# A change to a kernel

A Trainium2 kernel in Tile. Each change is traced through the code before it is run; then its result is given, and at the end why.

## The inputs

From the reference program:

~~~python
D_MODEL = 2048
BATCH = 1
SEQ = 256
DEPTH = 1
POOL_WINDOWS = (2, 4, 8, 16)
POOL_GROUPS = 4
POOL_WIDTH = D_MODEL // 2
POOL_GROUP_DIM = POOL_WIDTH // POOL_GROUPS
GLA_HEADS = 4
GLA_KEY_DIM = D_MODEL // 2
GLA_VALUE_DIM = D_MODEL
GLA_HEAD_K = GLA_KEY_DIM // GLA_HEADS
GLA_HEAD_V = GLA_VALUE_DIM // GLA_HEADS
GLA_GATE_RANK = 16
GLA_GATE_TAU = 16.0
GLA_CHUNK = 64
D_FF = -(-8 * D_MODEL // (3 * 256)) * 256
N_BRANCHES = 2
EPS = 1e-6
IN_SIZES = (POOL_WIDTH, GLA_KEY_DIM, GLA_KEY_DIM, GLA_VALUE_DIM, GLA_GATE_RANK, GLA_VALUE_DIM, N_BRANCHES * D_MODEL)
D_IN = sum(IN_SIZES)
DEPTH_2 = 2
MEM_TOKENS = 256
ROPE_THETA = 10000.0
Q_BLOCK = 128
MLA_HEADS = D_MODEL // 256
QK_NOPE_DIM = 128
QK_ROPE_DIM = 64
QK_HEAD_DIM = QK_NOPE_DIM + QK_ROPE_DIM
V_HEAD_DIM = 128
Q_LORA_RANK = D_MODEL // 4
KV_LORA_RANK = D_MODEL // 8
MLA_WIDTH = MLA_HEADS * V_HEAD_DIM
CONV_WIDTH = D_MODEL // 4
CONV_K = 3
MEM_HEADS = 4
MEM_HEAD_DIM = D_MODEL // 16
def setup_inputs(seed=0):
    out = dict(first_inputs(seed))
    for name, value in second_inputs(seed + 1).items():
        if name != "x":
            out[name + "_2"] = value
    return out
def setup_inputs(seed=0):
    import zlib
    import numpy as np
    out = dict(_drawn_inputs(seed))
    spreads = {}
    factors = {'b_branch_gates': 8.0,
     'q_norm_g_2': 8.0,
     'kv_norm_g_2': 8.0,
     'mem_norm_g_2': 8.0,
     'post_norm_g_2': 3.627}
    for name, (base, spread) in spreads.items():
        noise = np.random.default_rng([zlib.crc32(name.encode()), seed]).standard_normal(out[name].shape)
        drawn = base * np.exp(spread * noise) if base else spread * noise
        out[name] = __import__('jax').numpy.asarray(drawn.astype(out[name].dtype))
    for name, factor in factors.items():
        out[name] = (out[name] * factor).astype(out[name].dtype)
    return out
~~~

## The kernel

This version passes the check below. Parts that the changes do not touch are left out, as marked.

~~~python
from contextlib import ExitStack
import numpy as np
import concourse.bacc as bacc
import concourse.bass as bass
import concourse.tile as tile
from concourse import mybir
from concourse.bass_utils import run_bass_kernel_spmd
F32 = mybir.dt.float32
F32R = mybir.dt.float32r
I32 = mybir.dt.int32
U8 = mybir.dt.uint8
AF = mybir.ActivationFunctionType
ALU = mybir.AluOpType
AX = mybir.AxisListType
P = 128
T = 256
D = 2048
EPS = 1e-6
FF = 5632
FF_PARTS = ((0, 16), (16, 16), (32, 12))
LEVELS = (1, 2, 4, 8, 16, 32, 64)
MASK_COLS = 128 + 64 * len(LEVELS)
MLA_SCALE = 192.0 ** -0.5
MEM_SCALE = 128.0 ** -0.5
GATE_ORDER = (4, 5, 6, 7, 0, 1, 2, 3)
CLOSING = ("wout", "fd2", "wo0", "wo1")
LOOK = 3
WARM = 12
PA, PB, PC = 3, 3, 3
GLA_GAP = 26
MLA_GAP = 2
SPLIT_BUFS = 5
RAW_BUFS = 3
SLOTS = 64
INV_FREQ = [float.fromhex(s) for s in (
# ... lines 36 to 42 left out
    "0x1.4b96c00000000p-12 0x1.f1502a0000000p-13 0x1.74eea60000000p-13 0x1.17a8e40000000p-13"
).split()]
def two_pi_pieces(count):
    from fractions import Fraction
    two_pi = 2 * Fraction(31415926535897932384626433832795028841971693993751, 10 ** 49)
    out, rest = [], two_pi
    for _ in range(count):
# ... lines 50 to 52 left out
        while Fraction(2) ** (e + 1) <= rest:
            e += 1
        unit = Fraction(2) ** (e - 11)
        piece = (rest // unit) * unit
        out.append(float(piece))
        rest -= piece
        if rest == 0:
            break
    return out
VECS = (
    [("mix_pre", 16), ("mix_post", 16), ("ffn_pre", 16), ("ffn_post", 16), ("b_gate", 8),
     ("pool_scale", 8), ("gla", 4), ("bg0", 16), ("bg1", 16)]
    + [(f"{n}{l}", w) for l in range(2) for n, w in
       (("pre", 16), ("post", 16), ("mem", 16), ("qn", 4), ("kvn", 2), ("cw0_", 4), ("cw1_", 4), ("cw2_", 4))]
)
VOFF = {}
_o = 0
for _n, _w in VECS:
    VOFF[_n] = (_o, _w)
    _o += _w
NVEC = _o
class Group:
    def __init__(self, name, kind, kt, width, n, host):
        self.name, self.kind, self.kt, self.width, self.n, self.host = name, kind, kt, width, n, host
        self.gk = next(g for g in ((8, 6, 4, 2) if kind == "T" else (4, 2)) if kt % g == 0)
        self.sk = 2 if kind == "N" else 3 if self.gk == 6 else min(4, self.gk)
        self.ng = kt // self.gk
def plan():
    g = []
    def T_(name, kt, n, host):
        g.append(Group(name, "T", kt, 256, n, host))
    def N_(name, kt, width, n, host):
        g.append(Group(name, "N", kt, width, n, host))
    win = lambda i: i["w_in"][0]
    gv = lambda i: np.concatenate([win(i)[:, 5120:5136], win(i)[:, 3072:5120]], axis=1)
    cut = lambda w, o, n: [w[:, o + 256 * c:o + 256 * c + 256] for c in range(n)]
    qk = lambda pair: (lambda i: [win(i)[:, o + 256 * h:o + 256 * h + 256] for h in (2 * pair, 2 * pair + 1) for o in (2048, 1024)])
    N_("gv0", 16, 416, 1, lambda i: [gv(i)[:, :416]])
    T_("qk0", 16, 4, qk(0))
# ... lines 92 to 127 left out
MIXED = ("conv", "conv", "conv", "uqr", "conv", "att", "conv", "att", "conv", "att", "qm", "att", "qm")
def granules():
# ... lines 130 to 132 left out
    def add(g, c):
        for q in range(g.ng):
            out.append(("w_" + g.name, c * g.ng + q, [(g, c, q * g.gk, g.gk, 0)]))
    def bundle(array, row, parts):
        off, items = 0, []
        for g, c in parts:
            items.append((g, c, 0, g.kt, off))
            off += g.kt * g.width
        out.append((array, row, items))
    for g in groups:
        base, l = g.name[:-1], g.name[-1]
        if base == "conv":
            count = {}
            for b in MIXED:
                c = count[b] = count.get(b, -1) + 1
                if b == "att":
                    bundle("w_att" + l, c, [(by_name[n + l], c) for n in ("uqn", "ukn", "ukv")])
                else:
                    add(by_name[b + l], c)
        elif g.name == "wpool":
            bundle("w_wpool", 0, [(g, c) for c in range(4)])
        elif base not in ("uqr", "qm", "uqn", "ukn", "ukv"):
            for c in range(MIXED.count("gate") if base == "gate" else 0, g.n):
                add(g, c)
    return out
def pack(group, inputs):
    out = []
    for w in group.host(inputs):
        w = w.reshape(group.ng, group.gk, P, group.width)
        out.append(w.transpose(0, 2, 1, 3).reshape(group.ng, P, group.gk * group.width))
    return np.concatenate(out, axis=0)
def host_arrays(inputs):
# ... lines 165 to 170 left out
    col = lambda v: v.reshape(-1, P).T
    src = {"mix_pre": f["norm_mix_pre"][0], "mix_post": f["norm_mix_post"][0], "ffn_pre": f["norm_ffn_pre"][0],
           "ffn_post": f["norm_ffn_post"][0], "b_gate": f["b_gate"][0], "pool_scale": f["pool_scale"][0],
           "gla": f["gla_norm"][0], "bg0": f["b_branch_gates"][0, 0], "bg1": f["b_branch_gates"][0, 1]}
    for l in range(2):
        src.update({f"pre{l}": f["pre_norm_g_2"][l], f"post{l}": f["post_norm_g_2"][l], f"mem{l}": f["mem_norm_g_2"][l],
                    f"qn{l}": f["q_norm_g_2"][l], f"kvn{l}": f["kv_norm_g_2"][l]})
        for j in range(3):
            src[f"cw{j}_{l}"] = f["conv_w_2"][l, j]
    arrays["vecs"] = np.ascontiguousarray(np.concatenate([col(src[n]) for n, _ in VECS], axis=1))
    fm = lambda a: np.ascontiguousarray(a[0].reshape(T, 8, 2, P).transpose(1, 3, 2, 0).reshape(8, P, 2 * T))
    arrays["xT"] = fm(f["x"])
    arrays["memT"] = fm(f["mem_2"])
    arrays["wgu"] = np.ascontiguousarray(f["w_gate_up"][0])
    arrays["pos"] = np.ascontiguousarray(f["positions_2"][0].reshape(2, P).T)
    arrays["c_ident"] = np.eye(P, dtype=np.float32)
    j, i = np.arange(P)[:, None], np.arange(P)[None, :]
    masks = [j == i]
    for s in LEVELS:
        up = np.arange(64) // s * 2 * s + s + np.arange(64) % s
        masks.append((j // (2 * s) == up[None] // (2 * s)) & (j // s % 2 == 0))
    arrays["c_masks"] = np.ascontiguousarray(np.concatenate(masks, axis=1).astype(np.float32))
    t = np.arange(T) + 1
    cnt = np.stack([1.0 / np.minimum(t, w) for w in (2, 4, 8, 16)]).astype(np.float32)
    arrays["c_count"] = np.ascontiguousarray(np.broadcast_to(cnt[:, None, None, :], (4, P, 2, T)).reshape(4, P, 2 * T))
    arrays["c_freq"] = np.ascontiguousarray(np.broadcast_to(np.array(INV_FREQ, np.float32)[None], (P, 32)))
    return arrays
def strided(ap, offset, dims):
    return bass.AP(tensor=ap.tensor, offset=ap.offset + offset, ap=[list(ap.ap[0])] + [list(d) for d in dims])
def v2(t):
    return t.rearrange("p (a t) -> p a t", t=T)
class Act:
    def __init__(self, k, name, n):
        self.t = [k.new(f"{name}{s}", F32R) for s in range(n)]
        self.ready = set()
    def both(self, kt):
        return self.t[kt]
    def hi(self, kt):
        return self.t[kt][:, :T]
    def lo(self, kt):
        return self.t[kt][:, T:]
class Kernel:
    def __init__(self, ctx, tc, ins, out):
        self.tc, self.nc, self.ins, self.out = tc, tc.nc, ins, out
        pool = lambda name, bufs, **kw: ctx.enter_context(tc.tile_pool(name=name, bufs=bufs, **kw))
        self.cp = pool("const", 1)
        self.sp = pool("small", 2)
        self.raw = pool("raw", RAW_BUFS)
        self.spl = pool("split", SPLIT_BUFS)
        self.slots = pool("slots", SLOTS)
        self.pm = pool("pmain", 2, space=bass.MemoryType.PSUM)
# ... lines 222 to 225 left out
    def _n(self, name):
        self.uid += 1
        return f"{name}_{self.uid}"
    def new(self, name, dt=F32):
        return self.slots.tile([P, 2 * T], dt, tag="slot", name=self._n(name))
    def aux(self, name="aux"):
        return self.pa.tile([P, 2, T], F32, tag="aux", name=self._n(name))
    def small(self, shape, tag, bufs=4, dt=F32):
        return self.sp.tile(shape, dt, tag=tag, bufs=bufs, name=self._n(tag))
    def vec(self, name, i):
        o = VOFF[name][0]
        return self.vecs[:, o + i:o + i + 1]
    def vecb(self, name, i, n):
        o = VOFF[name][0]
        return self.vecs[:, o + i:o + i + n].unsqueeze(2).to_broadcast([P, n, T])
    @staticmethod
    def tok(ap, n=2):
        return ap.unsqueeze(1).to_broadcast([P, n, T])
    def start(self, gen):
        self.gens.append(gen)
    def advance(self):
        for g in list(self.gens):
            try:
                next(g)
            except StopIteration:
                self.gens.remove(g)
    def need(self, key):
        n = 0
        while key not in self.S:
            n += 1
            assert n < 10000, key
            self.advance()
        return self.S[key]
    def wait(self, key):
        while key not in self.S:
            yield
        return self.S[key]
    def pause(self, n):
        for _ in range(n):
            yield
    def staggered(self, gens, gap):
        active, pending, n = [], list(gens), 0
        while active or pending:
            if pending and n % gap == 0:
                active.append(pending.pop(0))
            n += 1
            for g in list(active):
                try:
                    next(g)
                except StopIteration:
                    active.remove(g)
            yield
    def split(self, act, kt, src, scale=1.0):
        nc = self.nc
        nc.scalar.mul(act.hi(kt), src, scale)
        nc.vector.scalar_tensor_tensor(act.lo(kt), src, scale, act.hi(kt).bitcast(F32), ALU.mult, ALU.subtract)
        act.ready.add(kt)
    def rstd(self, acc, dim, key, urgent=False):
        nc = self.nc
        n = 2
        if not urgent:
            nc.vector.tensor_add(acc[:, :T], acc[:, :T], acc[:, T:2 * T])
            n = 1
            yield from self.pause(2)
        ps = self.aux("st")
        pv = ps[:, 0, 0:2]
        for i in range(2):
            for q in range(n):
                nc.tensor.matmul(pv[:, i:i + 1], acc[:, q * T + i * P:q * T + (i + 1) * P], self.ones[:, 0:1],
                                 start=(i == 0 and q == 0), stop=(q == n - 1), skip_group_check=True)
        ms = self.small([P, 2], "ms")
        nc.vector.tensor_scalar(ms, pv, 1.0 / dim, EPS, ALU.mult, ALU.add)
        rs = self.small([P, 2], "rs_" + key, 1)
        nc.gpsimd.tensor_tensor(rs, ms, self.mhalf, op=ALU.pow)
        dg = self.small([P, 2, P], "diag", 1)
        for i in range(2):
            nc.vector.tensor_scalar(dg[:, i], self.ident, rs[:, i:i + 1], None, ALU.mult)
        yield
        if not urgent:
            yield
        pb = self.aux("rb")
        nc.tensor.matmul(pb[:, 0], self.ones, dg.rearrange("p a b -> p (a b)"), start=True, stop=True)
        if urgent:
            return rs, pb[:, 0]
        rb = self.small([P, T], "rb_" + key, 1)
        nc.scalar.copy(rb, pb[:, 0])
        return rs, rb
    def build_stream(self):
        self.units = []
        self.granules = granules()
        self.loaded = {}
        made = {}
        for gi, (_, _, items) in enumerate(self.granules):
            for g, c, k0, n, off in items:
                ch = made.setdefault((g.name, c), {"g": g, "c": c, "ps": None})
                for k in range(0, n, g.sk):
                    at, m = off + k * g.width, g.sk * g.width
                    u = self.units[-1] if self.units else None
                    if u is None or u["gran"] != gi or u["m"] + m > 1024:
                        u = {"gran": gi, "off": at, "m": 0, "subs": [], "lastg": False}
                        self.units.append(u)
                    u["subs"].append({"ch": ch, "unit": u, "off": u["m"], "kt": k0 + k, "n": g.sk, "last": k0 + k + g.sk >= g.kt})
                    u["m"] += m
            self.units[-1]["lastg"] = True
    def load(self, gi, parts=1):
        if gi >= len(self.granules):
            return
        array, row, items = self.granules[gi]
        t = self.loaded[gi] = self.raw.tile([P, 2048], F32, tag="raw", name=self._n("raw"))
        g, _, _, n, off = items[-1]
        m = (off + n * g.width) // parts
        for q in range(parts):
            self.nc.sync.dma_start(t[:, q * m:(q + 1) * m], self.ins[array][row][:, q * m:(q + 1) * m])
    def do_split(self, i):
        u = self.units[i]
        m = u["m"]
        raw = self.loaded[u["gran"]][:, u["off"]:u["off"] + m]
        wh = u["wh"] = self.spl.tile([P, 1024], F32R, tag="wh", name=self._n("wh"))
        wl = u["wl"] = self.spl.tile([P, 1024], F32R, tag="wl", name=self._n("wl"))
        self.nc.scalar.copy(wh[:, :m], raw)
        self.nc.vector.tensor_sub(wl[:, :m], raw, wh[:, :m].bitcast(F32))
        if u["lastg"]:
            self.load(u["gran"] + RAW_BUFS)
    def do_mm(self, s):
        ch = s["ch"]
        g, c = ch["g"], ch["c"]
        mm = self.nc.tensor.matmul
        w = g.width
        if ch["ps"] is None:
            if g.kt < 8 and g.width == 256:
                ch["ps"] = self.aux("short")
            elif g.name in CLOSING and c == 7:
                ch["ps"] = [self.aux("close") for _ in range(2)]
            else:
                ch["ps"] = self.pm.tile([P, 1024], F32, tag="pm", name=self._n("pm"))
            ch["act"] = self.acts(g.name, c)
        ps, act, wh, wl = ch["ps"], ch["act"], s["unit"]["wh"], s["unit"]["wl"]
        closing = g.name in CLOSING and c == 7
        for kk in range(s["n"]):
            tries = 0
            while s["kt"] + kk not in act.ready:
                tries += 1
                assert tries < 1000, (g.name, s["kt"] + kk)
                self.advance()
        order = [(kk, j) for kk in range(s["n"]) for j in range(2)]
        if closing and s["last"]:
            order.sort(key=lambda a: a[1])
        for kk, j in order:
            kt = s["kt"] + kk
            st, en = kt == 0, kt == g.kt - 1
            o = s["off"] + kk * w
            if g.kt < 8 and w == 256:
                st, out = st and j == 0, ps[:, j]
                js = slice(j * P, (j + 1) * P)
                if g.kind == "N":
                    ops = [(act.hi(kt)[:, js], wh[:, o:o + w]), (act.hi(kt)[:, js], wl[:, o:o + w]), (act.lo(kt)[:, js], wh[:, o:o + w])]
                else:
                    h, l = wh[:, o + j * P:o + (j + 1) * P], wl[:, o + j * P:o + (j + 1) * P]
                    ops = [(h, act.hi(kt)), (h, act.lo(kt)), (l, act.hi(kt))]
# ... lines 385 to 387 left out
            if g.kind == "N":
                out = ps[:, 512 * j:512 * j + w]
                tk = slice(j * P, (j + 1) * P)
                mm(out, act.hi(kt)[:, tk], wh[:, o:o + w], start=st, stop=False)
                mm(out, act.hi(kt)[:, tk], wl[:, o:o + w], start=False, stop=False)
                mm(out, act.lo(kt)[:, tk], wh[:, o:o + w], start=False, stop=en)
                continue
            h, l = wh[:, o + j * P:o + (j + 1) * P], wl[:, o + j * P:o + (j + 1) * P]
            if closing:
                out = ps[j][:, 0]
                mm(out, h, act.hi(kt), start=st, stop=False)
                mm(out, h, act.lo(kt), start=False, stop=False)
                mm(out, l, act.hi(kt), start=False, stop=en)
            else:
                out = ps[:, 512 * j:512 * j + T]
                mm(ps[:, 512 * j:512 * j + 2 * T], h, act.both(kt), start=st, stop=en, skip_group_check=True)
                mm(out, l, act.hi(kt), start=False, stop=en, skip_group_check=True)
        if s["last"]:
            gen = getattr(self, "evac_" + g.name.rstrip("0123456789"))(g.name, c, ps)
            if gen is not None:
                self.start(gen)
            ch["ps"] = None
    def total(self, ps, rb=None, dst=None):
        nc = self.nc
        v = ps.rearrange("p (j x t) -> p j x t", x=2, t=T)
        t = v2(self.new("low"))
        nc.scalar.copy(t, v[:, :, 1])
        d = t if dst is None else dst
        nc.vector.tensor_add(d, v[:, :, 0], t)
        if rb is not None:
            nc.vector.tensor_mul(d, d, self.tok(rb))
        return d
    def run(self):
        self.build_stream()
        self.constants()
        n = len(self.units)
        self.begin()
        for i in range(n):
            if i + LOOK < n:
                self.do_split(i + LOOK)
            for s in self.units[i]["subs"]:
                self.do_mm(s)
            self.advance()
        while self.gens:
            self.advance()
    def constants(self):
        nc, cp, ins = self.nc, self.cp, self.ins
        self.ones = cp.tile([P, P], F32, name="ones")
        nc.gpsimd.memset(self.ones, 1.0)
        self.mhalf = cp.tile([P, 2], F32, name="mhalf")
        nc.gpsimd.memset(self.mhalf, -0.5)
        warm = self.small([P, 1], "warm", 1)
        nc.scalar.activation(warm, self.ones[:, 0:1], AF.Exp)
        ps = self.aux("warm")
        for _ in range(WARM):
            nc.tensor.matmul(ps[:, 0, :P], self.ones, self.ones, start=True, stop=True)
        self.vecs = cp.tile([P, NVEC], F32, name="vecs")
        xs = self.x = [self.new("x") for _ in range(8)]
        x = lambda s: nc.sync.dma_start(xs[s], ins["xT"][s])
        x(0)
        nc.sync.dma_start(self.vecs, ins["vecs"])
        self.load(0, 2)
        x(1)
        x(2)
        self.load(1)
        x(3)
        x(4)
        x(5)
        self.load(2)
        x(6)
        x(7)
        self.ident = cp.tile([P, P], F32, name="ident")
        nc.sync.dma_start(self.ident, ins["c_ident"])
        self.masks = cp.tile([P, MASK_COLS], U8, name="masks")
        for a in range(0, MASK_COLS, 288):
            mf = self.new("maskf")[:, :288]
            nc.sync.dma_start(mf, ins["c_masks"][:, a:a + 288])
            nc.gpsimd.tensor_copy(self.masks[:, a:a + 288], mf)
        self.wgu = [self.new("wgu")[:16] for _ in range(2)]
        for a in range(2):
            nc.sync.dma_start(self.wgu[a], ins["wgu"][:, 512 * a:512 * a + 512])
        self.freq = cp.tile([P, 32], F32, name="freq")
        nc.sync.dma_start(self.freq, ins["c_freq"])
        self.pos = cp.tile([P, 2], I32, name="pos")
        nc.sync.dma_start(self.pos, ins["pos"])
    def begin(self):
        nc, cp = self.nc, self.cp
        h = self.S["h_b1"] = Act(self, "h", 16)
        def pair(q):
            for kt in (2 * q, 2 * q + 1):
                self.split(h, kt, v2(self.x[kt // 2])[:, kt % 2], self.vec("mix_pre", kt))
        for q in range(LOOK):
            pair(q)
            self.do_split(q)
        def rest():
            for q in range(LOOK, 8):
                pair(q)
                yield
        self.start(rest())
        self.hbg = cp.tile([P, 32], F32, name="hbg")
        o = VOFF["bg0"][0]
        nc.vector.tensor_scalar(self.hbg, self.vecs[:, o:o + 32], 0.5, None, ALU.mult)
        self.hgla = cp.tile([P, 4], F32, name="hgla")
        o = VOFF["gla"][0]
        nc.vector.tensor_scalar(self.hgla, self.vecs[:, o:o + 4], 0.5, None, ALU.mult)
        self.start(self.stats_of(self.x, "b1", LOOK))
        self.start(self.rope_tables())
    def stats_of(self, tiles, key, delay=0):
        nc = self.nc
        eng = nc.vector if key == "b1" else nc.gpsimd
        acc = None
        yield from self.pause(delay)
        for s, t in enumerate(tiles):
            sq = self.new("sq")
            nc.scalar.activation(sq, t, AF.Square)
            if acc is None:
                acc = sq
            else:
                eng.tensor_add(acc, acc, sq)
            if s % 2:
                yield
        rs, rb = yield from self.rstd(acc, D, "h")
        self.S["rs_" + key], self.S["rb_" + key] = rs, rb
    def rope_tables(self):
        nc = self.nc
        yield from self.pause(10)
        pf = self.small([P, 2], "posf", 1)
        nc.vector.tensor_copy(pf, self.pos)
        ang = self.small([P, 2, 32], "ang", 1)
        nt = self.small([P, 2, 32], "angn", 1)
        for i in range(2):
            nc.vector.tensor_scalar(ang[:, i], self.freq, pf[:, i:i + 1], None, ALU.mult)
        magic = 12582912.0
        for e, count in ((24, 5), (12, 4), (0, 4)):
            unit = 2.0 ** e
            nc.vector.tensor_scalar(nt, ang, 1.0 / (2 * np.pi * unit), magic, ALU.mult, ALU.add)
            nc.vector.tensor_scalar(nt, nt, magic, None, ALU.subtract)
            for piece in two_pi_pieces(count):
                nc.vector.scalar_tensor_tensor(ang, nt, -piece * unit, ang, ALU.mult, ALU.add)
            yield
        nc.vector.tensor_scalar(ang, ang, 3.1415925, -3.1415925, ALU.min, ALU.max)
        sin = self.small([P, 2, 32], "sin", 1)
        cos = self.small([P, 2, 32], "cos", 1)
        nc.scalar.activation(nt, ang, AF.Abs)
        nc.scalar.activation(sin, ang, AF.Sin)
        nc.scalar.activation(cos, nt, AF.Sin, bias=float(np.pi / 2), scale=-1.0)
        self.S["rope"] = (sin, cos)
    def acts(self, name, c):
        base = name.rstrip("0123456789")
        if base in ("gv", "p", "qk", "ga", "r", "gb"):
            return self.S["h_b1"]
        if base == "wpool":
            return self.need(("d", c))
        if base in ("bra", "brb", "wout"):
            return self.need({"bra": "pool", "brb": "og", "wout": "mix"}[base])
        if base in ("mk", "mv"):
            return self.need("mem_" + name)
        if base == "fu":
            return self.need("h_ffn")
        if base == "fd":
            return self.need("f" + name[2])
        l = name[-1]
        return self.need({"lat": "h_l", "conv": "h_l", "qm": "h_l", "gate": "h_l", "uqn": "qlat", "uqr": "qlat",
                          "ukn": "kvlat", "ukv": "kvlat", "wo": "y"}[base] + l)
    def evac_gv(self, name, c, ps):
        nc = self.nc
        c += int(name[2])
        w = 400 if c == 4 else 416
        rs = yield from self.wait("rs_b1")
        lo, hi = c * 416, c * 416 + w
        if c == 0:
            self.S["v"] = {}
            gl = self.small([P, 2, 16], "glr", 1)
            for i in range(2):
                nc.scalar.mul(gl[:, i], ps[:, 512 * i:512 * i + 16], rs[:, i:i + 1])
            self.start(self.gate_rank(gl))
        for h in range(4):
# ... lines 565 to 567 left out
            for i in range(2):
                if (h, i) not in self.S["v"]:
                    self.S["v"][h, i] = self.new("v")
                nc.scalar.mul(self.S["v"][h, i][:, a - 16 - 512 * h:b - 16 - 512 * h],
                              ps[:, 512 * i + a - lo:512 * i + b - lo], rs[:, i:i + 1])
            if b == 16 + 512 * h + 512:
                self.S["v_done", h] = True
    def gate_rank(self, gl):
        nc = self.nc
        yield
        ps = self.aux("glrT")
        for i in range(2):
            nc.tensor.transpose(ps[:16, 0, i * P:(i + 1) * P], gl[:, i], self.ident)
        yield
        gT = self.cp.tile([16, T], F32, name="glrT")
        nc.scalar.copy(gT, ps[:16, 0])
        self.S["glrT"] = gT
    def evac_qk(self, name, c, ps):
        nc = self.nc
        rb = yield from self.wait("rb_b1")
        h = 2 * int(name[2]) + c // 2
        t = self.new("kq")
        if c % 2 == 0:
            self.total(ps, rb, v2(t))
            self.S["k", h] = t
        else:
            self.total(ps, None, v2(t))
            nc.vector.scalar_tensor_tensor(v2(t), v2(t), 0.0625, self.tok(rb), ALU.mult, ALU.mult)
            self.S["q", h] = t
            if h == 0:
                self.start(self.staggered([self.gla_head(a) for a in range(4)], GLA_GAP))
    def evac_p(self, name, c, ps):
        nc = self.nc
        rb = yield from self.wait("rb_b1")
        p = self.total(ps, rb)
        cnt = self.new("count")
        nc.sync.dma_start(cnt, self.ins["c_count"][c])
        bufs = [v2(self.new("win")) for _ in range(2)]
        yield
        cur = p
        for n in range(c + 1):
            dst, step = bufs[n % 2], 1 << n
            nc.vector.tensor_add(dst[:, :, step:], cur[:, :, step:], cur[:, :, :T - step])
            nc.vector.tensor_copy(dst[:, :, :step], cur[:, :, :step])
            cur = dst
            if n % 2:
# ... lines 614 to 619 left out
        for j in range(2):
            self.split(d, j, cur[:, j])
        self.S["d", c] = d
    def evac_wpool(self, name, c, ps):
        if c == 0:
            self.S["pool"] = Act(self, "pool", 8)
        for j in range(2):
            self.split(self.S["pool"], 2 * c + j, ps[:, j], self.vec("pool_scale", 2 * c + j))
    def gla_head(self, h):
        nc = self.nc
        gT = yield from self.wait("glrT")
        K = yield from self.wait(("k", h))
        Q = yield from self.wait(("q", h))
        pu = self.aux("u")
        for c in range(2):
            o = (2 * (h % 2) + c) * P
            nc.tensor.matmul(pu[:, c], self.wgu[h // 2][:, o:o + P], gT, start=(c == 0), stop=True, skip_group_check=True)
        B, F = self.new("B"), self.new("F")
        nc.gpsimd.memset(B, 0.0)
        at = self.new("at")
        nc.gpsimd.memset(at[:, :384], 0.0)
        yield
        e = self.new("e")
        for c in range(2):
            b = self.vec("b_gate", 2 * h + c)
            nc.vector.tensor_scalar(v2(F)[:, c], pu[:, c], b, 0.0, ALU.add, ALU.min)
            nc.scalar.activation(v2(e)[:, c], pu[:, c], AF.Abs, bias=b)
# ... lines 647 to 651 left out
        W, PS = {}, {}
        def prep(li):
            s = 1 << (li - 1)
            if li > 1:
                q = s // 2
                half = lambda t, o: strided(t, o, [[s, 2 * T // s], [1, q]])
                end = lambda o: strided(F, o, [[s, 2 * T // s], [0, q]])
                nc.vector.tensor_add(half(B, 0), half(B, 0), end(s - 1))
                nc.vector.tensor_add(half(F, q), half(F, q), end(q - 1))
            x, w = self.new("xd"), self.new("w")
            for src, kq, o in ((B, K, 0), (F, Q, s)):
# ... lines 663 to 666 left out
        def products(li):
# ... lines 668 to 670 left out
            for c in range(2):
# ... lines 672 to 674 left out
                for i in range(2):
                    tk = slice(i * P, (i + 1) * P)
                    o = ps[:, 0, i * P:(i + 1) * P]
                    if li:
                        a = v2(w)[:, c, tk]
                        b = strided(w, c * T + i * P + s, [[2 * s, 64 // s], [1, s]])
                        o = o[:, 0:64].rearrange("p (b s) -> p b s", s=s)
                    else:
                        a, b = v2(K)[:, c, tk], v2(Q)[:, c, tk]
                    nc.tensor.matmul(o, a, b, start=(i == 0 and c == 0), stop=(c == 1), skip_group_check=True)
        def keep(li):
            ps = PS.pop(li)
            if li == nlev - 1:
                nc.vector.tensor_copy(at[:, P:2 * P], ps[:, 0, :P])
                return
            s = 1 << max(li - 1, 0)
            dst = [[2 * s, 64 // s], [1, s]] if li else [[1, P]]
            src = [[s, 64 // s], [1, s]] if li else [[1, P]]
            m = strided(self.masks, 64 + 64 * li if li else 0, [[0, 2]] + src)
            nc.vector.copy_predicated(strided(at, s if li else 0, [[2 * P, 2]] + dst), m, strided(ps, 0, [[P, 2]] + src))
        for st in range(nlev + 3):
            if 2 <= st < nlev + 2:
# ... lines 697 to 706 left out
        o = [self.new("o") for _ in range(2)]
        acc = None
        for half in range(2):
            ps = self.aux("o")
            for a in range(2):
                vt = slice((2 * half + a) * P, (2 * half + a + 1) * P)
                nc.tensor.matmul(ps[:, a], v[0][:, vt], at[:, 0:T], start=(a == 0), stop=False, skip_group_check=True)
                nc.tensor.matmul(ps[:, a, P:], v[1][:, vt], at[:, T:T + P], start=False, stop=True, skip_group_check=True)
            yield
            sq = self.new("sq")
            nc.scalar.activation(v2(sq), ps, AF.Square)
            g = self.hgla[:, 2 * half:2 * half + 2].unsqueeze(2).to_broadcast([P, 2, T])
            nc.vector.tensor_mul(v2(o[half]), ps, g)
            if half:
                nc.vector.tensor_add(acc, acc, sq)
            else:
                acc = sq
        _, rb = yield from self.rstd(acc, 512, "o")
        for half in range(2):
            nc.vector.tensor_mul(v2(o[half]), v2(o[half]), self.tok(rb))
        self.S["o", h] = o
    def evac_bra(self, name, c, ps):
        self.S["ya", c] = self.total(ps)
    def evac_brb(self, name, c, ps):
        self.S["yb", c] = self.total(ps)
    def evac_r(self, name, c, ps):
# ... lines 733 to 739 left out
        yield
        nc.vector.scalar_tensor_tensor(t, t, 1.0, z, ALU.add, ALU.mult)
        o = yield from self.wait(("o", c // 2))
        nc.vector.tensor_mul(t, t, v2(o[c % 2]))
        yield
        for j in range(2):
            self.split(self.S["og"], 2 * c + j, t[:, j])
    def gate(self, c, ps, b):
        nc = self.nc
        z = self.total(ps, self.S["rb_b1"])
        yield
        t = v2(self.new("th"))
        for j in range(2):
            o = 16 * b + 2 * c + j
            nc.scalar.activation(t[:, j], z[:, j], AF.Tanh, scale=0.5, bias=self.hbg[:, o:o + 1])
        yield
        return t
    def evac_ga(self, name, c, ps):
        t = yield from self.gate(c, ps, 0)
        ya = self.S["ya", c]
        self.nc.vector.scalar_tensor_tensor(ya, t, 1.0, ya, ALU.add, ALU.mult)
    def evac_gb(self, name, c, ps):
        nc = self.nc
        if c == 0:
            self.S["mix"] = Act(self, "mix", 16)
        t = yield from self.gate(c, ps, 1)
        nc.vector.scalar_tensor_tensor(t, t, 1.0, self.S.pop(("yb", c)), ALU.add, ALU.mult)
        nc.vector.tensor_add(t, t, self.S.pop(("ya", c)))
        yield
        for j in range(2):
            self.split(self.S["mix"], 2 * c + j, t[:, j], 0.5)
    def post(self, c, ps, gain, nxt, add=None):
        nc = self.nc
        if c == 0:
            self.mg, self.acc = [], self.new("acc")
        m = self.new("mg")
        self.mg.append(m)
        if c < 7:
            y = self.total(ps) if ps is not None else add
            yield
            sq = v2(self.new("sq") if c else self.acc)
            nc.scalar.activation(sq, y, AF.Square)
            yield
            nc.vector.tensor_mul(v2(m), y, self.vecb(gain, 2 * c, 2))
            if c:
                nc.vector.tensor_add(v2(self.acc), v2(self.acc), sq)
            return
        ys = []
        for j in range(2):
            y = ps[j][:, 0]
            if add is not None:
                nc.vector.tensor_add(add[:, j], add[:, j], y)
                y = add[:, j]
            sq = self.new("sq")[:, :T]
            nc.scalar.activation(sq, y, AF.Square)
            nc.vector.tensor_add(self.acc[:, j * T:(j + 1) * T], self.acc[:, j * T:(j + 1) * T], sq)
            ys.append(y)
        for j in range(2):
            nc.vector.tensor_scalar(v2(m)[:, j], ys[j], self.vec(gain, 14 + j), None, ALU.mult)
        self.start(self.finish_post(nxt))
    def finish_post(self, nxt):
# ... lines 801 to 805 left out
        yield
        _, rb = yield from self.rstd(self.acc, D, "post", True)
        scale = lambda s: nc.vector.tensor_mul(v2(mg[s]), v2(mg[s]), self.tok(rb))
        if not nxt:
            scale(0)
            for s in range(8):
                if s < 7:
                    scale(s + 1)
                (nc.vector if s % 2 else nc.gpsimd).tensor_add(x[s], x[s], mg[s])
                nc.sync.dma_start(self.out[s], x[s])
            return
        kts = lambda st: (2 * st, 2 * st + 1)
        for st in range(10):
            if st < 8:
                scale(st)
                nc.gpsimd.tensor_add(x[st], x[st], mg[st])
            if 1 <= st <= 8:
                for kt in kts(st - 1):
# ... lines 824 to 831 left out
    def evac_wout(self, name, c, ps):
        if c == 0:
            self.x = [self.new("x") for _ in range(8)]
            for s in range(8):
                self.nc.sync.dma_start(self.x[s], self.ins["xT"][s])
            self.start(self.mem_prep(0, "mk0", "mv0"))
        yield from self.post(c, ps, "mix_post", ("ffn", "ffn_pre"))
    def mem_prep(self, l, *names):
        nc = self.nc
        raw = []
        def fetch():
            s = len(raw)
            if s < 8:
                raw.append(self.new("mem"))
                nc.sync.dma_start(raw[s], self.ins["memT"][s])
        for _ in range(3):
# ... lines 848 to 852 left out
        acc = None
# ... lines 854 to 870 left out
    def evac_mk(self, name, c, ps):
        rb = yield from self.wait("rb_mem")
        t = self.total(ps, rb)
        yield
        self.S[name, c] = self.heads(t)
        if c == 1:
            self.S.pop("mem_" + name)
    def heads(self, src):
        a = Act(self, "head", 2)
        for j in range(2):
            self.split(a, j, src[:, j])
        return a
    def values(self, ps, n, rs=None):
        nc = self.nc
        out = []
# ... lines 886 to 896 left out
    def evac_mv(self, name, c, ps):
        rs = yield from self.wait("rs_mem")
        self.S[name] = self.values(ps, 512, rs)
        self.S.pop("mem_" + name)
    def evac_fu(self, name, c, ps):
        nc = self.nc
        key = "f" + name[2]
        if c == 0:
            self.S[key] = Act(self, "f", FF_PARTS[int(name[2])][1])
        rb = yield from self.wait("rb_ffn")
        z = self.total(ps, rb)
        yield
# ... lines 909 to 916 left out
        part = int(name[2])
# ... lines 918 to 932 left out
    def evac_lat(self, name, c, ps):
        nc = self.nc
        l = name[-1]
        rs = yield from self.wait("rs_l" + l)
        if c == 0:
            self.ql = [self.new("ql") for _ in range(2)]
# ... lines 939 to 1036 left out
    def evac_uqn(self, name, c, ps):
        self.S["qT" + name[-1], c] = self.heads(ps)
    def evac_ukn(self, name, c, ps):
        self.S["kT" + name[-1], c] = self.heads(ps)
    def evac_uqr(self, name, c, ps):
# ... lines 1042 to 1044 left out
        parts = []
# ... lines 1046 to 1056 left out
        self.start(self.rope_qT(l, parts))
    def rope_qT(self, l, parts):
        nc = self.nc
        yield from self.pause(2)
# ... lines 1061 to 1070 left out
    def evac_ukv(self, name, c, ps):
        l = name[-1]
        self.S["vN" + l, c] = self.values(ps, 256)
        if c == 0:
            self.start(self.staggered([self.mla_head(l, h) for h in range(8)], MLA_GAP))
    def softmax_pv(self, ps, scale, v, out):
# ... lines 1077 to 1104 left out
        nc.scalar.copy(out, po[:, 0])
    def scores(self, ps, i, q, k, h, last):
        tk = slice(i * P, (i + 1) * P)
        mm = lambda a, b, st, en: self.nc.tensor.matmul(ps[:, i], a, b, start=st, stop=en, skip_group_check=True)
        mm(q.hi(h)[:, tk], k.hi(h), i == 0, False)
        mm(q.hi(h)[:, tk], k.lo(h), False, False)
        mm(q.lo(h)[:, tk], k.hi(h), False, last)
        return mm
# ... lines 1113 to 1134 left out
    def evac_qm(self, name, c, ps):
        l = name[-1]
        t = self.total(ps, self.S["rb_l" + l])
        yield
        q = self.heads(t)
        yield from self.pause(PA)
        o = v2(self.new("att"))
        yield from self.staggered([self.memory_head(l, c, h, q, o) for h in range(2)], 2)
        self.S["mixer" + l, 6 + c] = o
    def memory_head(self, l, c, h, q, o):
        ps = self.aux("sc")
        for i in range(2):
            self.scores(ps, i, q, self.S["mk" + l, c], h, True)
        yield
        a = (2 * c + h) * P
        v = [[x[:, a:a + P] for x in t] for t in self.S["mv" + l]]
        yield from self.softmax_pv(ps, MEM_SCALE, v, o[:, h])
    def evac_gate(self, name, c, ps):
# ... lines 1153 to 1162 left out
        key = ("mixer" + l, GATE_ORDER[c])
        yield from self.wait(key)
        nc.vector.tensor_mul(t, t, self.S.pop(key))
        yield
        for j in range(2):
            self.split(self.S["y" + l], 2 * c + j, t[:, j], 0.5)
    def evac_wo(self, name, c, ps):
        l = name[-1]
        if c == 0 and l == "0":
            self.start(self.mem_prep(1, "mv1"))
        yield from self.post(c, ps, "post" + l, ("l1", "pre1") if l == "0" else None)
def build(tc, ins, out):
    with ExitStack() as ctx:
        k = Kernel(ctx, tc, ins, out)
        with tc.manual_schedule():
            k.run()
def kernel(**inputs):
    arrays = host_arrays(inputs)
    nc = bacc.Bacc("TRN2", target_bir_lowering=False, num_devices=1)
    ins = {n: nc.dram_tensor(n, a.shape, mybir.dt.from_np(a.dtype), kind="ExternalInput").ap() for n, a in arrays.items()}
    out = nc.dram_tensor("outT", (8, P, 2 * T), F32, kind="ExternalOutput").ap()
    with tile.TileContext(nc) as tc:
        build(tc, ins, out)
    r = run_bass_kernel_spmd(nc, [arrays], core_ids=[0])
    y = r.results[0]["outT"]
    return np.ascontiguousarray(y.reshape(8, P, 2, T).transpose(3, 0, 2, 1).reshape(1, T, D))
~~~

## The check

Each version is built for the chip and then run in the instruction-level simulator with its race detector on. The run must end, and the outputs must be finite and agree with the reference within bounds. A version can fail by a data race, a semaphore race, a deadlock, NaN or inf, wrong values, a read of memory that it has not written, or a refusal by the build. The simulator fills memory that was never written with NaN and refuses most reads of bytes that still belong to an earlier tile. Tile gives a tile its slot at its first write; tiles of one tag take their slots in the order in which the code first writes them, while other ready work may be reordered; a deadlock over slots is found when the kernel is built.

## Change 1, to the kernel above

~~~diff
--- before.py
+++ after.py
@@ -280,13 +280,13 @@
         nc.scalar.mul(act.hi(kt), src, scale)
         nc.vector.scalar_tensor_tensor(act.lo(kt), src, scale, act.hi(kt).bitcast(F32), ALU.mult, ALU.subtract)
         act.ready.add(kt)
-    def rstd(self, acc, dim, key, urgent=False):
+    def rstd(self, acc, dim, key, urgent=False, gap=2):
         nc = self.nc
         n = 2
         if not urgent:
             nc.vector.tensor_add(acc[:, :T], acc[:, :T], acc[:, T:2 * T])
             n = 1
-            yield from self.pause(2)
+            yield from self.pause(gap)
         ps = self.aux("st")
         pv = ps[:, 0, 0:2]
         for i in range(2):
@@ -300,9 +300,7 @@
         dg = self.small([P, 2, P], "diag", 1)
         for i in range(2):
             nc.vector.tensor_scalar(dg[:, i], self.ident, rs[:, i:i + 1], None, ALU.mult)
-        yield
-        if not urgent:
-            yield
+        yield from self.pause(1 if urgent else gap)
         pb = self.aux("rb")
         nc.tensor.matmul(pb[:, 0], self.ones, dg.rearrange("p a b -> p (a b)"), start=True, stop=True)
         if urgent:
@@ -318,13 +316,14 @@
         for gi, (_, _, items) in enumerate(self.granules):
             for g, c, k0, n, off in items:
                 ch = made.setdefault((g.name, c), {"g": g, "c": c, "ps": None})
-                for k in range(0, n, g.sk):
-                    at, m = off + k * g.width, g.sk * g.width
+                step = g.sk if gi else 1
+                for k in range(0, n, step):
+                    at, m = off + k * g.width, step * g.width
                     u = self.units[-1] if self.units else None
-                    if u is None or u["gran"] != gi or u["m"] + m > 1024:
+                    if u is None or u["gran"] != gi or u["m"] + m > (1024 if gi else 512):
                         u = {"gran": gi, "off": at, "m": 0, "subs": [], "lastg": False}
                         self.units.append(u)
-                    u["subs"].append({"ch": ch, "unit": u, "off": u["m"], "kt": k0 + k, "n": g.sk, "last": k0 + k + g.sk >= g.kt})
+                    u["subs"].append({"ch": ch, "unit": u, "off": u["m"], "kt": k0 + k, "n": step, "last": k0 + k + step >= g.kt})
                     u["m"] += m
             self.units[-1]["lastg"] = True
     def load(self, gi, parts=1):
@@ -334,8 +333,11 @@
         t = self.loaded[gi] = self.raw.tile([P, 2048], F32, tag="raw", name=self._n("raw"))
         g, _, _, n, off = items[-1]
         m = (off + n * g.width) // parts
-        for q in range(parts):
+        def piece(q):
             self.nc.sync.dma_start(t[:, q * m:(q + 1) * m], self.ins[array][row][:, q * m:(q + 1) * m])
+        if parts > 1:
+            return (piece(q) for q in range(parts))
+        piece(0)
     def do_split(self, i):
         u = self.units[i]
         m = u["m"]
@@ -442,59 +444,72 @@
         for _ in range(WARM):
             nc.tensor.matmul(ps[:, 0, :P], self.ones, self.ones, start=True, stop=True)
         self.vecs = cp.tile([P, NVEC], F32, name="vecs")
+        dma = nc.sync.dma_start
+        vecs = lambda a, b: dma(self.vecs[:, a:b], ins["vecs"][:, a:b])
         xs = self.x = [self.new("x") for _ in range(8)]
-        x = lambda s: nc.sync.dma_start(xs[s], ins["xT"][s])
-        x(0)
-        nc.sync.dma_start(self.vecs, ins["vecs"])
-        self.load(0, 2)
+        x = lambda s: dma(xs[s], ins["xT"][s])
+        half = lambda s, j: dma(xs[s][:, j * T:(j + 1) * T], ins["xT"][s][:, j * T:(j + 1) * T])
+        half(0, 0)
+        vecs(0, 16)
+        w = self.load(0, 4)
+        next(w)
+        half(0, 1)
+        next(w)
         x(1)
+        next(w)
+        next(w)
         x(2)
         self.load(1)
         x(3)
         x(4)
-        x(5)
         self.load(2)
-        x(6)
-        x(7)
+        for q in range(5, 8):
+            x(q)
+        vecs(16, NVEC)
         self.ident = cp.tile([P, P], F32, name="ident")
-        nc.sync.dma_start(self.ident, ins["c_ident"])
+        dma(self.ident, ins["c_ident"])
+    def more_constants(self):
+        nc, cp, ins = self.nc, self.cp, self.ins
+        dma = nc.sync.dma_start
+        self.wgu = [self.new("wgu")[:16] for _ in range(2)]
+        for a in range(2):
+            dma(self.wgu[a], ins["wgu"][:, 512 * a:512 * a + 512])
+        self.freq = cp.tile([P, 32], F32, name="freq")
+        dma(self.freq, ins["c_freq"])
+        self.pos = cp.tile([P, 2], I32, name="pos")
+        dma(self.pos, ins["pos"])
         self.masks = cp.tile([P, MASK_COLS], U8, name="masks")
+        yield from self.pause(4)
+        o = VOFF["bg0"][0]
+        self.hbg = cp.tile([P, 32], F32, name="hbg")
+        nc.vector.tensor_scalar(self.hbg, self.vecs[:, o:o + 32], 0.5, None, ALU.mult)
+        o = VOFF["gla"][0]
+        self.hgla = cp.tile([P, 4], F32, name="hgla")
+        nc.vector.tensor_scalar(self.hgla, self.vecs[:, o:o + 4], 0.5, None, ALU.mult)
         for a in range(0, MASK_COLS, 288):
             mf = self.new("maskf")[:, :288]
-            nc.sync.dma_start(mf, ins["c_masks"][:, a:a + 288])
+            dma(mf, ins["c_masks"][:, a:a + 288])
             nc.gpsimd.tensor_copy(self.masks[:, a:a + 288], mf)
-        self.wgu = [self.new("wgu")[:16] for _ in range(2)]
-        for a in range(2):
-            nc.sync.dma_start(self.wgu[a], ins["wgu"][:, 512 * a:512 * a + 512])
-        self.freq = cp.tile([P, 32], F32, name="freq")
-        nc.sync.dma_start(self.freq, ins["c_freq"])
-        self.pos = cp.tile([P, 2], I32, name="pos")
-        nc.sync.dma_start(self.pos, ins["pos"])
+            yield from self.pause(4)
     def begin(self):
         nc, cp = self.nc, self.cp
         h = self.S["h_b1"] = Act(self, "h", 16)
-        def pair(q):
-            for kt in (2 * q, 2 * q + 1):
-                self.split(h, kt, v2(self.x[kt // 2])[:, kt % 2], self.vec("mix_pre", kt))
+        def part(kt):
+            self.split(h, kt, v2(self.x[kt // 2])[:, kt % 2], self.vec("mix_pre", kt))
         for q in range(LOOK):
-            pair(q)
+            part(q)
             self.do_split(q)
         def rest():
-            for q in range(LOOK, 8):
-                pair(q)
-                yield
+            for kt in range(LOOK, 16):
+                part(kt)
+                if kt % 2:
+                    yield
         self.start(rest())
-        self.hbg = cp.tile([P, 32], F32, name="hbg")
-        o = VOFF["bg0"][0]
-        nc.vector.tensor_scalar(self.hbg, self.vecs[:, o:o + 32], 0.5, None, ALU.mult)
-        self.hgla = cp.tile([P, 4], F32, name="hgla")
-        o = VOFF["gla"][0]
-        nc.vector.tensor_scalar(self.hgla, self.vecs[:, o:o + 4], 0.5, None, ALU.mult)
-        self.start(self.stats_of(self.x, "b1", LOOK))
+        self.start(self.stats_of(self.x, "b1", 2))
+        self.start(self.more_constants())
         self.start(self.rope_tables())
     def stats_of(self, tiles, key, delay=0):
         nc = self.nc
-        eng = nc.vector if key == "b1" else nc.gpsimd
         acc = None
         yield from self.pause(delay)
         for s, t in enumerate(tiles):
@@ -503,14 +518,14 @@
             if acc is None:
                 acc = sq
             else:
-                eng.tensor_add(acc, acc, sq)
-            if s % 2:
+                nc.gpsimd.tensor_add(acc, acc, sq)
+            if s % 2 or key == "b1":
                 yield
-        rs, rb = yield from self.rstd(acc, D, "h")
+        rs, rb = yield from self.rstd(acc, D, "h", gap=1 if key == "b1" else 2)
         self.S["rs_" + key], self.S["rb_" + key] = rs, rb
     def rope_tables(self):
         nc = self.nc
-        yield from self.pause(10)
+        yield from self.pause(60)
         pf = self.small([P, 2], "posf", 1)
         nc.vector.tensor_copy(pf, self.pos)
         ang = self.small([P, 2, 32], "ang", 1)
~~~

### Trace

1. Hunks in diff order.
- `rstd`: new `gap=2`; the pauses before `st` and before `rb` use it. Tags `st`, `rb`, `diag`, `rs_`.
- `build_stream`: for granule 0, step 1 and a 512-column cap; other granules unchanged. Touches `wh`/`wl` (5 buffers).
- `load`: with `parts > 1` it returns a generator of DMA pieces.
- `constants`: `vecs` loaded in two DMAs, `x[0]` in two halves, granule 0 in four pieces; the remainder moves out.
- `more_constants`: a generator that makes `wgu`, `freq`, `pos`, `masks`, `hbg` and `hgla`.
- `begin`: 3 single `part(kt)` instead of 3 pairs; `rest` starts at kt 3.
- `stats_of`: the `b1` sum moves to GpSimd, one tile per yield, delay 2, gap 1.
- `rope_tables`: pause 60 instead of 10.

2. `rstd`. For other callers, `gap` is 2: `pause(gap)` gives two yields, and `pause(1 if urgent else gap)` gives 1 or 2, equal to the removed `yield` pair. With gap 1 the matmul on `acc` is emitted one advance after `tensor_add(acc[:, :T], ...)`, but it is still emitted after it. Yields do not carry the dependency; the tile accesses do, and the semaphore comes from them. `dg` is written before the pause and read after it. This closes.

3. Units of granule 0. `gv0` is kind N with kt 16, so gk = 4 and sk = 2, width 416. A granule is 4·416 = 1664 columns. With step 1: k = 0 gives at 0, m 416; k = 1 has 416 + 416 = 832 > 512, so a new unit starts at off 416; then 832 and 1248. That makes four units with one sub each, kt 0 to 3, `n` = 1. The last ends at 1664, inside the raw tile's 2048. `last` is k + 1 >= 16, false for all four. `lastg` is set on unit 3 only. Granules 1 to 3 keep two units of 832 each, so `gv0` has ten units, 0 to 9.

In `do_mm`, `range(s["n"])` gives kk = 0, `o` = 0, and `wh[:, 0:416]` was written by `do_split`. `st` is true at kt 0 only and `en` at kt 15 only. Each half j writes `ps[:, 512 * j:512 * j + w]`, its own 2 KiB bank, so one start does not clear the other half.

4. Does every piece of granule 0 get loaded? `load` contains no `yield` statement of its own; only the returned expression is a generator. So `self.loaded[0]` is set by the call itself. m = 1664 // 4 = 416, and `next(w)` appears four times, covering 0:416 up to 1248:1664. `load(1)` and `load(2)` take `piece(0)` in their own frames, so the closure over `t` and `m` in `w` is not rebound. Later `load(u["gran"] + RAW_BUFS)` calls use parts = 1 and run at once.

5. Slots of `raw` and `wh`. In `begin`, `do_split(0..2)` loads nothing further. At i = 0, `do_split(3)` has `lastg` and calls `load(3)`, which reuses granule 0's buffer after all four splits have been emitted. For `wh`, `do_split(i + 3)` comes before `do_mm` of unit i and wants the slot of unit i − 2, whose matmuls were emitted two trips earlier. At i = 2, unit 5 takes unit 0's slot. No later instruction holds a needed slot.

6. Readiness of `h`. `begin` makes kt 0, 1, 2. `rest` on advance 1 makes kt 3 and yields since 3 is odd; advance 2 makes 4 and 5; advance 3 makes 6 and 7; advance 8 makes 16 − 1 = 15 as the last. Unit 3 needs kt 3 after three advances. Unit 4 needs 4 and 5 after four. Unit 9 needs 14 and 15 after nine. The `tries` loop is not entered.

7. Partial constants. `vec("mix_pre", kt)` reads columns 0 to 15, written by `vecs(0, 16)`. `part(0)` reads `x[0]` columns 0:256, written by `half(0, 0)`; `part(1)` reads 256:512, written by `half(0, 1)`. The other columns arrive by `vecs(16, NVEC)`, issued in `constants`, before any reader such as `hbg`. Each DMA is waited on through its own dependency, not by queue order.

8. Is anything in `more_constants` read before it is written? Advance 1 issues `wgu`, `freq` and `pos`. Advance 5 makes `hbg`, `hgla` and mask columns 0:288; advance 9 makes 288:576, and 576 = `MASK_COLS`. `rope_tables` reads `pos` after 60 pauses. `gla_head` starts only at `qk0` c = 1. `qk0` has gk 8 and sk 4, thus four units per chunk: c = 0 is units 10 to 13 and c = 1 is 14 to 17. The heads thus start at advance 18 or later, after everything. `gate` comes later still. `ident` stays in `constants`, ahead of `rstd`'s `dg`.

9. Does the later statistic hold PSUM too long? `stats_of` pauses on advances 1 and 2; s = 0 to 7 run on advances 3 to 10; the fold is on 11, `st` on 12, `rb` and `S["rs_b1"]` on 13. `evac_gv` was started at unit 9 and sits behind `stats_of` in `gens`, so it evacuates on advance 13. `pm` has 2 buffers: `gv0` holds one and `qk0` c = 0 takes the second at unit 10. The third is wanted at unit 14, after advance 14. The release is emitted first, so no slot cycle. `gate_rank` then transposes on advance 15, using `ident`. The buffer count of `pa` is in the part of `__init__` left out; `st`, `rb` and `glrT` are still taken and drained one after another.

10. GpSimd sum. `nc.gpsimd.tensor_add(acc, acc, sq)` takes SBUF fp32 operands only; the Trainium skill bars GpSimd from PSUM alone. It also warns that consecutive Pool instructions do not synchronise the Q7 cores, yet each core here reads and writes only its own 16 partitions of `acc`, elementwise, so no core reads another's output. The later Vector fold waits across engines through the tile dependency. On this queue the mask copies wait for `maskf` DMAs, whose sync-queue predecessors wait only on splits emitted earlier; no cycle forms.

11. The `slot` tag. First writes in order include x 8, h 16, `wgu` 2, sq 8 and `maskf` 2, that is 36 of 64 before the first projections settle. The sq and `maskf` tiles have no reader beyond their own step (except the first, `acc`). `wgu` lives until the heads read it, as it must. The moved allocations add no tile to the total.

12. Rope delay. `S["rope"]` is set about advance 64. The `lat` and `uqr` consumers are partly left out, but they follow the first block: `w_in` alone has 2048 · 11280 elements, about 176 units of 131072, before any of the second layer's projections. The tables are therefore in place with a wide margin.

13. Weighing. No fault is found. The riskiest change is the later `rs_b1` against two `pm` buffers, closed by the advance-13 release ahead of unit 14; next is the partial `vecs` load, closed by `vecs(0, 16)` covering all of `mix_pre`. The forecast is that the version passes, with the remaining doubt in the unseen lines.

Verdict before the run: it passes the check (chance of passing: 94 in 100).

### Result

The version passed the check.

## Why change 1 passed

A near version deadlocked:

~~~text
DeadlockException: Deadlock detected!
Tile pm_92_479 (needed by I-480, InstMatmult from kernel.py::407) is waiting for a slot of tag 'pm' of pool 'pmain' (bufs=2); all of that tag's slots are held by pm_39_168, pm_77_383.
Tile raw_104_536 (needed by I-537, InstDMACopy from kernel.py::339) is waiting for a slot of tag 'raw' of pool 'raw' (bufs=3); all of that tag's slots are held by raw_76_381, raw_82_425, raw_91_477.
If the tiles on a line above must be live at the same time, raise bufs= for their tag or give some of them another tag.
  line 1201, in kernel: with tile.TileContext(nc) as tc:
~~~

From that version to this one:

~~~diff
--- before.py
+++ after.py
@@ -281,5 +281,5 @@
         nc.vector.scalar_tensor_tensor(act.lo(kt), src, scale, act.hi(kt).bitcast(F32), ALU.mult, ALU.subtract)
         act.ready.add(kt)
-    def rstd(self, acc, dim, key, urgent=False):
+    def rstd(self, acc, dim, key, urgent=False, gap=2):
         nc = self.nc
         n = 2
@@ -287,5 +287,5 @@
             nc.vector.tensor_add(acc[:, :T], acc[:, :T], acc[:, T:2 * T])
             n = 1
-            yield from self.pause(2)
+            yield from self.pause(gap)
         ps = self.aux("st")
         pv = ps[:, 0, 0:2]
@@ -301,7 +301,5 @@
         for i in range(2):
             nc.vector.tensor_scalar(dg[:, i], self.ident, rs[:, i:i + 1], None, ALU.mult)
-        yield
-        if not urgent:
-            yield
+        yield from self.pause(1 if urgent else gap)
         pb = self.aux("rb")
         nc.tensor.matmul(pb[:, 0], self.ones, dg.rearrange("p a b -> p (a b)"), start=True, stop=True)
@@ -524,5 +522,5 @@
             if s % 2 or key == "b1":
                 yield
-        rs, rb = yield from self.rstd(acc, D, "h")
+        rs, rb = yield from self.rstd(acc, D, "h", gap=1 if key == "b1" else 2)
         self.S["rs_" + key], self.S["rb_" + key] = rs, rb
     def rope_tables(self):
~~~

The tightest place is the two-buffer tag `pm`. `gv0` makes units 0 to 9, and `qk0` with c = 0 makes units 10 to 13. The first accumulator is held until `evac_gv` passes `self.wait("rs_b1")`, the second until `evac_qk` passes `self.wait("rb_b1")`; `stats_of` sets both keys in one line. Unit 14 starts `qk0` with c = 1 and wants a third `pm` tile, before advance 15 is emitted.

The line that keeps this right is `gap=1 if key == "b1" else 2`. `stats_of` pauses on advances 1 and 2 and takes its eight tiles on 3 to 10. With gap 1 the fold is on 11, `st` on 12 and `rb` on 13, where `rs_b1` is set. `evac_gv` comes later in `gens` and reads its tile in that same advance, ahead of unit 14.

In the near version both pauses are 2, so `st` falls on 13 and `rb` on 15, after unit 14. The message names the result: `pm_92_479` waits while `pm_39_168` and `pm_77_383` hold both slots. The cycle is likely this: `evac_gv`'s `nc.scalar.mul` stands behind `nc.scalar.copy(rb, pb[:, 0])`, whose matmul stands behind the blocked matmul. The raw wait likely follows from it.

The rule, that a slot needs an emitted release that can run, comes from the code's `bufs` and the message.

The trace in hindsight. The forecast was right, and for the real cause. Step 9 decided it: `rs_b1` on advance 13, the third `pm` tile at unit 14. The near version's deadlock fits that count, with 15 in place of 13.

Step 6 has one false count: "advance 8 makes 16 − 1 = 15 as the last". Advance 1 makes kt 3 and advance n makes 2n and 2n + 1, so kt 15 comes on advance 7. Its conclusion stands. Step 1 calls `st` and `rb` tags; they are names, and both tiles have the tag `aux`, which changes nothing in the count.

Step 9 rested on partly left-out `evac_gv` and on an unseen buffer count for `pa`; step 12 rested on the left-out part of `plan`. The pass settles that the build finds no slot deadlock and that the rope tables come in time in this program. It settles nothing about the chip.

To carry over. When a change delays a statistic that an evacuation waits for, count the advance that sets its key against the unit that first writes the next tile of a PSUM tag with few buffers. Here two more advances than the passing count gave a deadlock.
